# A scratch matmul sequence run before the first feed-forward block, with its own SBUF pool and the accumulator banks

A Trainium2 kernel in Tile, reviewed for correctness before it was run.

## The reference

~~~python
import math
import jax, jax.numpy as jnp
from jax import lax
import numpy as np
D_MODEL = 2048
BATCH = 1
SEQ = 256
DEPTH = 1
DEC_BATCH = 8
DEC_SEQ = 1
PAST_LEN = 2048
PAGE_SIZE = 128
D_MIX = D_MODEL
D_RWKV = D_MIX // 2
D_CONV = D_MIX - D_RWKV
HEAD_DIM = 64
N_HEADS_RWKV = D_RWKV // HEAD_DIM
CONV_GROUP = 64
N_CONV_GROUPS = D_CONV // CONV_GROUP
DECAY_LORA = 64
ICLR_LORA = 64
GATE_LORA = 160
CONV_WIDTH = 31
N_MEM = 256
N_MEM_HEADS = 4
MEM_HEAD_DIM = D_MODEL // N_MEM_HEADS
D_FF = 5632
ALPHA = (2.0 * DEPTH) ** 0.25
BETA = (8.0 * DEPTH) ** -0.25
LN_EPS = 1e-5
GN_EPS = 64e-5
SHIFT_COLS = 3 * D_RWKV + DECAY_LORA + ICLR_LORA + GATE_LORA
IN_COLS = SHIFT_COLS + 2 * D_CONV
SPLITS = [D_RWKV, 2 * D_RWKV, 3 * D_RWKV, 3 * D_RWKV + DECAY_LORA, 3 * D_RWKV + DECAY_LORA + ICLR_LORA]
kernel_name = "hymba_rwkv7_conformer_macaron_deepnorm_step"
def layer_norm(x, g, b, eps=LN_EPS):
    xf = x.astype(jnp.float32)
    mu = jnp.mean(xf, axis=-1, keepdims=True)
    var = jnp.mean(jnp.square(xf - mu), axis=-1, keepdims=True)
    return ((xf - mu) * lax.rsqrt(var + eps) * g.astype(jnp.float32) + b.astype(jnp.float32)).astype(x.dtype)
def swiglu(x, w1, w3, w2):
    return (jax.nn.silu(x @ w1) * (x @ w3)) @ w2
def rwkv7_recurrence(state, r, decay, k, v, kk, a):
    def step(S, inp):
        r_t, w_t, k_t, v_t, kk_t, a_t = inp
        sa = jnp.einsum('bhvk,bhk->bhv', S, -kk_t)
        S = (S * w_t[:, :, None, :]
             + sa[..., None] * (kk_t * a_t)[:, :, None, :]
             + v_t[..., None] * k_t[:, :, None, :])
        y_t = jnp.einsum('bhvk,bhk->bhv', S, r_t)
        return S, y_t
    xs = tuple(jnp.swapaxes(t, 0, 1) for t in (r, decay, k, v, kk, a))
    S, ys = lax.scan(step, state, xs)
    return jnp.swapaxes(ys, 0, 1), S
def parallel_mixer(h, shift_prev, conv_prev, wkv_prev, p):
    B, T, _ = h.shape
    dt = h.dtype
    f32 = jnp.float32
    proj = h @ p['w_in']
    ps, pc = proj[..., :SHIFT_COLS], proj[..., SHIFT_COLS:]
    ps_prev = jnp.concatenate([shift_prev[:, None, :].astype(dt), ps[:, :-1]], axis=1)
    pm = ps + p['mu_shift'] * (ps_prev - ps)
    r, k, v, wd, ad, gd = jnp.split(pm, SPLITS, axis=-1)
    w_log = -jax.nn.softplus(-(p['w0'] + jnp.tanh(wd) @ p['w2_decay']).astype(f32)) - 0.5
    decay = jnp.exp(-jnp.exp(w_log))
    a = jax.nn.sigmoid((p['a0'] + ad @ p['a2_iclr']).astype(f32))
    g = (jax.nn.sigmoid(gd) @ p['g2_gate']).astype(f32)
    rf, kf, vf = r.astype(f32), k.astype(f32), v.astype(f32)
    kk = (kf * p['k_k'].astype(f32)).reshape(B, T, N_HEADS_RWKV, HEAD_DIM)
    kk = kk / jnp.maximum(jnp.linalg.norm(kk, axis=-1, keepdims=True), 1e-12)
    kf = kf * (1.0 + (a - 1.0) * p['k_a'].astype(f32))
    hd = lambda t: t.reshape(B, T, N_HEADS_RWKV, HEAD_DIM)
    rh, kh, vh, wh, ah = hd(rf), hd(kf), hd(vf), hd(decay), hd(a)
    y, wkv_new = rwkv7_recurrence(wkv_prev.astype(f32), rh, wh, kh, vh, kk, ah)
    mu = jnp.mean(y, axis=-1, keepdims=True)
    var = jnp.mean(jnp.square(y - mu), axis=-1, keepdims=True)
    yn = ((y - mu) * lax.rsqrt(var + GN_EPS)).reshape(B, T, D_RWKV)
    yn = yn * p['gn_g'].astype(f32) + p['gn_b'].astype(f32)
    bonus = (jnp.sum(rh * kh * p['r_k'].astype(f32), axis=-1, keepdims=True) * vh).reshape(B, T, D_RWKV)
    o_a = ((yn + bonus) * g).astype(dt)
    u = pc[..., :D_CONV] * jax.nn.sigmoid(pc[..., D_CONV:])
    ubuf = jnp.concatenate([conv_prev.astype(dt), u], axis=1)
    c = lax.conv_general_dilated(ubuf, p['conv_w'], window_strides=(1,), padding='VALID',
                                 dimension_numbers=('NWC', 'WIO', 'NWC'),
                                 feature_group_count=D_CONV) + p['conv_b']
    o_b = jax.nn.silu(layer_norm(c, p['conv_ln_g'], p['conv_ln_b']))
    merged = jnp.concatenate([o_a * p['beta_rwkv'], o_b * p['beta_conv']], axis=-1) @ p['w_out']
    return merged, ps[:, -1], ubuf[:, -(CONV_WIDTH - 1):], wkv_new
def mem_kv(mem, w_mk, w_mv):
    B = mem.shape[0]
    mk = (mem @ w_mk).reshape(B, N_MEM, N_MEM_HEADS, MEM_HEAD_DIM)
    mv = (mem @ w_mv).reshape(B, N_MEM, N_MEM_HEADS, MEM_HEAD_DIM)
    return mk, mv
def mem_attend(h, mk, mv, w_mq, w_mo):
    B, T, _ = h.shape
    q = (h @ w_mq).reshape(B, T, N_MEM_HEADS, MEM_HEAD_DIM)
    s = jnp.einsum('bthd,bshd->bhts', q, mk.astype(h.dtype)).astype(jnp.float32) / math.sqrt(MEM_HEAD_DIM)
    pr = jax.nn.softmax(s, axis=-1).astype(h.dtype)
    o = jnp.einsum('bhts,bshd->bthd', pr, mv.astype(h.dtype)).reshape(B, T, D_MODEL)
    return o @ w_mo
def trunk_layer(x, shift_prev, conv_prev, wkv_prev, mk, mv, p):
    x = layer_norm(ALPHA * x + 0.5 * swiglu(x, p['ffn1_w1'], p['ffn1_w3'], p['ffn1_w2']), p['ln1_g'], p['ln1_b'])
    mix, sh, cv, wkv = parallel_mixer(x, shift_prev, conv_prev, wkv_prev, p)
    x = layer_norm(ALPHA * x + mix, p['ln2_g'], p['ln2_b'])
    x = layer_norm(ALPHA * x + mem_attend(x, mk, mv, p['w_mq'], p['w_mo']), p['ln3_g'], p['ln3_b'])
    x = layer_norm(ALPHA * x + 0.5 * swiglu(x, p['ffn2_w1'], p['ffn2_w3'], p['ffn2_w2']), p['ln4_g'], p['ln4_b'])
    return x, sh, cv, wkv
def setup_inputs(seed: int = 0) -> dict:
    key = jax.random.key(seed)
    ks = iter(jax.random.split(key, 64))
    nrm = lambda shape, s=1.0: jax.random.normal(next(ks), shape, jnp.float32) * s
    gain = lambda n: 1.0 + nrm((DEPTH, n), 0.02)
    bias = lambda n: nrm((DEPTH, n), 0.02)
    L = DEPTH
    d = {}
    d['x_prompt'] = nrm((BATCH, SEQ, D_MODEL))
    d['x_sample'] = nrm((DEC_BATCH, DEC_SEQ, D_MODEL))
    d['mem_prompt'] = nrm((BATCH, N_MEM, D_MODEL))
    d['state_shift'] = nrm((L, DEC_BATCH, SHIFT_COLS))
    d['state_conv'] = nrm((L, DEC_BATCH, CONV_WIDTH - 1, D_CONV), 0.5)
    d['state_wkv'] = nrm((L, DEC_BATCH, N_HEADS_RWKV, HEAD_DIM, HEAD_DIM), 0.5)
    d['cache_mem_k'] = nrm((L, DEC_BATCH, N_MEM, N_MEM_HEADS, MEM_HEAD_DIM))
    d['cache_mem_v'] = nrm((L, DEC_BATCH, N_MEM, N_MEM_HEADS, MEM_HEAD_DIM))
    d['ffn1_w1'] = nrm((L, D_MODEL, D_FF), D_MODEL ** -0.5)
    d['ffn1_w3'] = nrm((L, D_MODEL, D_FF), D_MODEL ** -0.5)
    d['ffn1_w2'] = nrm((L, D_FF, D_MODEL), BETA * D_FF ** -0.5)
    d['ln1_g'] = gain(D_MODEL)
    d['ln1_b'] = bias(D_MODEL)
    d['w_in'] = nrm((L, D_MODEL, IN_COLS), D_MODEL ** -0.5)
    d['mu_shift'] = jax.random.uniform(next(ks), (L, SHIFT_COLS), jnp.float32)
    d['w0'] = jax.random.uniform(next(ks), (L, D_RWKV), jnp.float32, -6.0, -0.5)
    d['w2_decay'] = nrm((L, DECAY_LORA, D_RWKV), 0.1 * DECAY_LORA ** -0.5)
    d['a0'] = nrm((L, D_RWKV), 0.1)
    d['a2_iclr'] = nrm((L, ICLR_LORA, D_RWKV), 0.5 * ICLR_LORA ** -0.5)
    d['g2_gate'] = nrm((L, GATE_LORA, D_RWKV), GATE_LORA ** -0.5)
    d['k_k'] = 0.85 + nrm((L, D_RWKV), 0.05)
    d['k_a'] = 1.0 + nrm((L, D_RWKV), 0.05)
    d['r_k'] = nrm((L, N_HEADS_RWKV, HEAD_DIM), 0.1)
    d['gn_g'] = gain(D_RWKV)
    d['gn_b'] = bias(D_RWKV)
    d['conv_w'] = nrm((L, CONV_WIDTH, 1, D_CONV), CONV_WIDTH ** -0.5)
    d['conv_b'] = bias(D_CONV)
    d['conv_ln_g'] = gain(D_CONV)
    d['conv_ln_b'] = bias(D_CONV)
    d['beta_rwkv'] = gain(D_RWKV)
    d['beta_conv'] = gain(D_CONV)
    d['w_out'] = nrm((L, D_MIX, D_MODEL), BETA * D_MIX ** -0.5)
    d['ln2_g'] = gain(D_MODEL)
    d['ln2_b'] = bias(D_MODEL)
    d['w_mq'] = nrm((L, D_MODEL, D_MODEL), D_MODEL ** -0.5)
    d['w_mk'] = nrm((L, D_MODEL, D_MODEL), D_MODEL ** -0.5)
    d['w_mv'] = nrm((L, D_MODEL, D_MODEL), D_MODEL ** -0.5)
    d['w_mo'] = nrm((L, D_MODEL, D_MODEL), BETA * D_MODEL ** -0.5)
    d['ln3_g'] = gain(D_MODEL)
    d['ln3_b'] = bias(D_MODEL)
    d['ffn2_w1'] = nrm((L, D_MODEL, D_FF), D_MODEL ** -0.5)
    d['ffn2_w3'] = nrm((L, D_MODEL, D_FF), D_MODEL ** -0.5)
    d['ffn2_w2'] = nrm((L, D_FF, D_MODEL), BETA * D_FF ** -0.5)
    d['ln4_g'] = gain(D_MODEL)
    d['ln4_b'] = bias(D_MODEL)
    return d
def reference(x_prompt, x_sample, mem_prompt, state_shift, state_conv, state_wkv, cache_mem_k, cache_mem_v,
              ffn1_w1, ffn1_w3, ffn1_w2, ln1_g, ln1_b, w_in, mu_shift, w0, w2_decay, a0, a2_iclr, g2_gate,
              k_k, k_a, r_k, gn_g, gn_b, conv_w, conv_b, conv_ln_g, conv_ln_b, beta_rwkv, beta_conv, w_out,
              ln2_g, ln2_b, w_mq, w_mk, w_mv, w_mo, ln3_g, ln3_b, ffn2_w1, ffn2_w3, ffn2_w2, ln4_g, ln4_b):
    B = x_prompt.shape[0]
    dt = x_prompt.dtype
    hp, hs = x_prompt, x_sample
    sh_p_all, cv_p_all, wkv_p_all, mk_p_all, mv_p_all = [], [], [], [], []
    sh_s_all, cv_s_all, wkv_s_all = [], [], []
    for l in range(DEPTH):
        p = dict(ffn1_w1=ffn1_w1[l], ffn1_w3=ffn1_w3[l], ffn1_w2=ffn1_w2[l], ln1_g=ln1_g[l], ln1_b=ln1_b[l],
                 w_in=w_in[l], mu_shift=mu_shift[l], w0=w0[l], w2_decay=w2_decay[l], a0=a0[l],
                 a2_iclr=a2_iclr[l], g2_gate=g2_gate[l], k_k=k_k[l], k_a=k_a[l], r_k=r_k[l],
                 gn_g=gn_g[l], gn_b=gn_b[l], conv_w=conv_w[l], conv_b=conv_b[l], conv_ln_g=conv_ln_g[l],
                 conv_ln_b=conv_ln_b[l], beta_rwkv=beta_rwkv[l], beta_conv=beta_conv[l], w_out=w_out[l],
                 ln2_g=ln2_g[l], ln2_b=ln2_b[l], w_mq=w_mq[l], w_mo=w_mo[l], ln3_g=ln3_g[l], ln3_b=ln3_b[l],
                 ffn2_w1=ffn2_w1[l], ffn2_w3=ffn2_w3[l], ffn2_w2=ffn2_w2[l], ln4_g=ln4_g[l], ln4_b=ln4_b[l])
        mk_p, mv_p = mem_kv(mem_prompt, w_mk[l], w_mv[l])
        hp, sh_p, cv_p, wkv_p = trunk_layer(
            hp, jnp.zeros((B, SHIFT_COLS), dt), jnp.zeros((B, CONV_WIDTH - 1, D_CONV), dt),
            jnp.zeros((B, N_HEADS_RWKV, HEAD_DIM, HEAD_DIM), jnp.float32), mk_p, mv_p, p)
        hs, sh_s, cv_s, wkv_s = trunk_layer(
            hs, state_shift[l], state_conv[l], state_wkv[l], cache_mem_k[l], cache_mem_v[l], p)
        sh_p_all.append(sh_p); cv_p_all.append(cv_p); wkv_p_all.append(wkv_p)
        mk_p_all.append(mk_p); mv_p_all.append(mv_p)
        sh_s_all.append(sh_s); cv_s_all.append(cv_s); wkv_s_all.append(wkv_s)
    return (hp, hs,
            jnp.stack(sh_p_all), jnp.stack(cv_p_all), jnp.stack(wkv_p_all),
            jnp.stack(mk_p_all), jnp.stack(mv_p_all),
            jnp.stack(sh_s_all), jnp.stack(cv_s_all), jnp.stack(wkv_s_all))
_first_inputs = setup_inputs
def setup_inputs(seed=0):
    import zlib
    import numpy as np
    out = dict(_first_inputs(seed))
    spreads = {}
    factors = {'w2_decay': 8.0,
     'gn_g': 8.0,
     'gn_b': 8.0,
     'conv_b': 6.285,
     'conv_ln_g': 8.0,
     'conv_ln_b': 8.0,
     'beta_rwkv': 8.0,
     'beta_conv': 8.0,
     'ln2_g': 2.71,
     'ln2_b': 2.815,
     'ln3_g': 2.825,
     'ln3_b': 2.753,
     'ln4_g': 2.835,
     'ln4_b': 2.875}
    for name, (base, spread) in spreads.items():
        noise = np.random.default_rng([zlib.crc32(name.encode()), seed]).standard_normal(out[name].shape)
        drawn = base * np.exp(spread * noise) if base else spread * noise
        out[name] = __import__('jax').numpy.asarray(drawn.astype(out[name].dtype))
    for name, factor in factors.items():
        out[name] = (out[name] * factor).astype(out[name].dtype)
    return out
_narrow_inputs = setup_inputs
def setup_inputs(seed=0):
    out = dict(_narrow_inputs(seed))
    wider = {'r_k': 3.02,
     'gn_g': 4.81,
     'gn_b': 4.69,
     'conv_ln_g': 3.95,
     'conv_ln_b': 3.49,
     'beta_rwkv': 4.84,
     'beta_conv': 3.57,
     'ln4_g': 3.18,
     'ln4_b': 3.19}
    for name, times in wider.items():
        mean = out[name].mean()
        out[name] = (mean + times * (out[name] - mean)).astype(out[name].dtype)
    return out
_drawn_inputs = setup_inputs
def setup_inputs(seed=0):
    import zlib
    import numpy as np
    out = dict(_drawn_inputs(seed))
    spreads = {}
    factors = {}
    for name, (base, spread) in spreads.items():
        noise = np.random.default_rng([zlib.crc32(name.encode()), seed]).standard_normal(out[name].shape)
        drawn = base * np.exp(spread * noise) if base else spread * noise
        out[name] = __import__('jax').numpy.asarray(drawn.astype(out[name].dtype))
    for name, factor in factors.items():
        out[name] = (out[name] * factor).astype(out[name].dtype)
    return out
~~~

## The kernel before

This version passed the check below.

Parts that the change does not touch are left out, as marked.

~~~python
import math
from contextlib import ExitStack
import concourse.bass as bass
import concourse.tile as tile
from concourse import mybir
from concourse.masks import make_identity
F32 = mybir.dt.float32
F32R = mybir.dt.float32r
I32 = mybir.dt.int32
AF = mybir.ActivationFunctionType
ALU = mybir.AluOpType
AX = mybir.AxisListType
PSUM = bass.MemoryType.PSUM
DRAM = bass.MemoryType.DRAM
D = 2048
KD = 16
TP = 256
TB = 8
T = TP + TB
DFF = 5632
ALPHA = 2.0**0.25
EPS = 1e-5
GN_EPS = 64e-5
DECAY = -math.exp(-0.5)
C = 64
NC = TP // C
NP = 2 * NC
BLK = 0.1125 * 3
HS = (slice(0, 64), slice(64, 128))
B = C // 2
QS = tuple(slice(o, o + B) for o in range(0, 128, B))
MANUAL = False
NRAW, NSPLIT = 3, 4
MIX_ORDER = 'l0 p0 k0 r0 v0 h2 h3 k1 r1 v1 p2 k2 r2 h6 v2 h7 k3 r3 v3'
HEAD_PACE, DEC_PACE, OUT_PACE, CONV_PACE, ATT_PACE = 1.0, 0.85, 1.49, 1.0, 1.0
class Side:
    def __init__(self, tc, gen, at, pace=1.0):
        self.tc, self.gen, self.next, self.done, self.pace = tc, gen, at, False, pace
    def step(self, now):
        try:
# ... lines 41 to 43 left out
class Builder:
    def __init__(self, tc, I, O, es):
        self.tc, self.nc, self.I, self.O = tc, tc.nc, I, O
        self.n = 0
        P = lambda name, bufs, **kw: es.enter_context(tc.tile_pool(name=name, bufs=bufs, **kw))
# ... lines 49 to 57 left out
        self.banks()
        self.dram = P("dram", 1, space=DRAM)
        self.t = 0.0
        self.sides = []
        self.plan, self.raws, self.split = [], [], []
        self.nraw = self.nsplit = self.nused = self.nres = 0
    def banks(self, held=0):
        self.mis_stack.close()
        P = lambda name, bufs: self.mis_stack.enter_context(self.tc.tile_pool(name=name, bufs=bufs, space=PSUM))
        self.mis = P("mis", 4 - held)
        self.held = P("held", held) if held else None
    def place(self, pool, *tags):
        for t in tags:
            if isinstance(t, int):
                if t:
                    pool.tile([128, t // 4], F32, tag=self.uid("gap"), name=self.uid("gap"))
            else:
                tag, cols, dt = t
                pool.tile([128, cols], dt, tag=tag, name=self.uid(tag))
    def places(self):
        order = [224]
        for q in range(KD // 2):
            for k in (2 * q, 2 * q + 1):
                order += [(f"xh{k}", T, F32R), (f"xl{k}", T, F32R)]
            order += [(f"y{m}", T, F32) for m in range(4 * q, 4 * q + 4)] if q < KD // 4 else [128]
        self.place(self.act, *order)
    def gate_places(self, pool, first, gap):
        order = [gap]
        for i in range(first, DFF // 256, 2):
            for k in (i, i + 1):
                order += [(f"gh{k}", T, F32R), (f"gl{k}", T, F32R)]
            order.append(128)
        self.place(pool, *order)
    def uid(self, s):
        self.n += 1
        return f"{s}_{self.n}"
    def ct(self, shape, name, dt=F32):
        return self.const.tile(shape, dt, tag=name, name=name)
    def misc(self):
        return self.mis.tile([128, 512], F32, tag="mis", name=self.uid("mis"))
    def t1(self, tag, shape=(128, T), dt=F32, bufs=None):
        kw = {} if bufs is None else {"bufs": bufs}
        return self.tmp.tile(list(shape), dt, tag=tag, name=self.uid(tag), **kw)
    def mt(self, tag, shape=(128, T), dt=F32, bufs=1):
        return self.mx.tile(list(shape), dt, tag=tag, name=self.uid(tag), bufs=bufs)
    def start(self, gen, pace=1.0):
        s = Side(self.tc, gen, self.t, pace)
        self.sides.append(s)
        return s
    def pump(self):
        for s in self.sides:
            while not s.done and s.next <= self.t:
                s.step(self.t)
        self.sides = [s for s in self.sides if not s.done]
    def drive(self, gen):
        for cost in gen:
            self.t += cost
            self.pump()
    def finish(self, *sides):
        for s in sides:
            while not s.done:
                s.step(self.t)
        self.sides = [s for s in self.sides if not s.done]
    def consts(self):
        nc, I = self.nc, self.I
        self.ident = self.ct([128, 128], "ident")
        make_identity(nc, self.ident)
        self.ones = self.ct([128, 128], "ones")
        nc.vector.memset(self.ones, 1.0)
        warm = self.misc()
        for _ in range(WARM):
            nc.tensor.matmul(warm[:, :128], self.ones, self.ones, start=True, stop=True)
        self.eps_t = {}
        for i, e in enumerate((EPS, 4 * EPS, GN_EPS)):
            t = self.ct([128, 1], f"eps{i}")
            nc.vector.memset(t, e)
            self.eps_t[e] = t
    def loaded(self, name, shape):
        t = self.ct(shape, name)
        with self.behind():
            self.nc.sync.dma_start(t, self.I[name])
        return t
    def behind(self):
        return self.tc.issue_after(self.lastraw.ins)
    def hold(self):
        return self.tc.issue_after(self.mark.ins) if self.mark is not None else ExitStack()
    def lnvec(self, n, m):
        c = LN[n] + m
        return self.lnv[:, c : c + 1]
    def split_from(self, src, hi, lo):
        a = self.nc.scalar.activation(hi, src, AF.Copy)
        return a, self.nc.vector.tensor_tensor(lo, src, hi.bitcast(F32), ALU.subtract)
    def xtiles(self):
        hi = [self.act.tile([128, T], F32R, tag=f"xh{k}", name=self.uid("xh")) for k in range(KD)]
        lo = [self.act.tile([128, T], F32R, tag=f"xl{k}", name=self.uid("xl")) for k in range(KD)]
        return hi, lo
    def split_in(self, pool, src, n, hi, lo, between=None, keep=None):
        W = 4
        def load(h):
            t = pool.tile([128, W, T], F32, tag="nat", name=self.uid("nat"), bufs=2)[:, :, :n]
            if keep is not None:
                with self.behind():
                    self.nc.sync.dma_start(t, src[:, W * h : W * h + W])
                self.nc.gpsimd.dma_start(keep[:, W * h : W * h + W], t)
            elif h:
                self.nc.sync.dma_start(t, src[:, W * h : W * h + W])
            else:
                self.nc.sync.dma_start(t[:, :1], src[:, :1])
                between(1, (slice(0, 2),))
                self.nc.sync.dma_start(t[:, 1:], src[:, 1:W])
                between(1, (slice(2, 4),))
            return t
        loaded = [load(0)]
        if between is not None:
            between(EARLY)
        for h in range(KD // W):
# ... lines 174 to 176 left out
            for k in range(W):
                kk = W * h + k
                with self.hold():
                    self.first.append(self.split_from(loaded[h][:, k], hi[kk], lo[kk]))
                yield 1.5
    def load_x(self, pool):
# ... lines 183 to 185 left out
        def some(n=4):
            want = len(self.first) + n
            while len(self.first) < want and next(gen, None) is not None:
                pass
        def ready(k):
            calls[0] += 1
            if calls[0] % 8 == 5:
                some()
        self.first = []
        some(1)
        self.some = some
        self.ready = ready
        return hi, lo
    def fetch(self, ahead=NRAW, parts=(slice(None),)):
        nc = self.nc
        if parts[0].start == 2:
            src, kk, cc = self.plan[0]
            nc.sync.dma_start(
                self.raws[0].rearrange("p (k c) -> p k c", c=cc)[:, parts[0]],
# ... lines 205 to 207 left out
        while self.nraw < len(self.plan) and self.nraw < self.nsplit + ahead:
            src, kk, cc = self.plan[self.nraw]
            raw = self.wraw.tile([128, 1024], F32, tag="raw", name=self.uid("raw"))[:, : kk * cc]
            dst, src = raw.rearrange("p (k c) -> p k c", c=cc), src.rearrange("(k p) c -> p k c", p=128)
# ... lines 212 to 215 left out
    def prepare(self):
        while self.nsplit < len(self.plan) and self.nsplit < self.nused + NSPLIT:
# ... lines 218 to 221 left out
            hi = self.whi.tile([128, 1024], F32R, tag="hi", name=self.uid("whi"))[:, :n]
            lo = self.wlo.tile([128, 1024], F32R, tag="lo", name=self.uid("wlo"))[:, :n]
            with ExitStack() as es:
                if self.nsplit < len(FIRST):
                    for x in self.first[FIRST[self.nsplit]]:
                        es.enter_context(self.tc.issue_after(x.ins))
                for c in (slice(0, n // 2), slice(n // 2, n)) if self.nsplit == 0 else (slice(0, n),):
                    self.pulse = self.split_from(raw[:, c], hi[:, c], lo[:, c])
                    if self.nsplit == 0 and c.start == 0:
# ... lines 231 to 234 left out
    def chunk(self):
        self.prepare()
        i = self.nused
        self.nused += 1
        (hi, lo), (_, kk, cc) = self.split[i], self.plan[i]
        self.split[i] = None
        v = lambda t: t.rearrange("p (k c) -> p k c", c=cc)
        return v(hi), v(lo), kk, cc
    def mm3(self, out, wh, wl, xh, xl, start, stop):
        nc = self.nc
        nc.tensor.matmul(out, wh, xh, start=start, stop=False)
        nc.tensor.matmul(out, wh, xl, start=False, stop=False)
        self.mark = nc.tensor.matmul(out, wl, xh, start=False, stop=stop)
    def newacc(self):
        return self.acc.tile([128, 512], F32, tag="acc", name=self.uid("acc"))
    @staticmethod
    def wide(w, c0, cols, k0=0, nk=KD, ks=None):
        kk = 1024 // cols
        ks = ks or [(k, min(kk, nk - k)) for k in range(0, nk, kk)]
        out = [(w[128 * (k0 + k) : 128 * (k0 + k + n), c0 : c0 + cols], n, cols) for k, n in ks]
        return out, [k + i for k, n in ks for i in range(n)]
    def gemm(self, work, xh, xl, n=T, ready=None):
        nt = [w[0][0][2] // 128 for w in work]
        accs = [[self.newacc() for _ in range(t)] for t in nt]
        ks = work[0][1]
        pos = 0
        for ci in range(len(work[0][0])):
            for a in accs:
                wh, wl, kk, _ = self.chunk()
                for k in range(kk):
                    kx, p = ks[pos + k], pos + k
                    if ready is not None:
                        ready(kx)
                    for m, acc in enumerate(a):
                        sl = slice(128 * m, 128 * m + 128)
                        self.mm3(
                            acc[:, :n], wh[:, k, sl], wl[:, k, sl], xh[kx][:, :n], xl[kx][:, :n], p == 0, p == len(ks) - 1
                        )
                    yield BLK * len(a)
            pos += kk
        return accs
    def center(self, ys):
        nc = self.nc
# ... lines 278 to 281 left out
        ps = self.misc()
        nc.tensor.matmul(ps[:, :T], self.ones, s, start=True, stop=True)
        c = self.t1("lnc", bufs=1)
        nc.scalar.activation(c, ps[:, :T], AF.Copy, scale=1.0 / (128 * len(ys)))
        return c
    def ln_add(self, L, z, pool=None):
# ... lines 288 to 290 left out
        if not L:
            for n, x in (("lns1", z), ("lns2", sq)):
                L.append(self.t1(n, bufs=1) if pool is None else pool.tile([128, TS], F32, tag=n + "w", name=self.uid(n)))
                if pool is not None:
                    nc.gpsimd.memset(L[-1][:, T:], 0.0)
                nc.vector.tensor_copy(L[-1][:, :T], x)
        else:
# ... lines 298 to 300 left out
    def ln_stats(self, L, eps):
        nc = self.nc
        p1, p2 = self.misc(), self.misc()
        nc.tensor.matmul(p1[:, :T], self.ones, L[0], start=True, stop=True)
        nc.tensor.matmul(p2[:, :T], self.ones, L[1], start=True, stop=True)
        mz, v, rs = self.t1("lnmz", bufs=1), self.t1("lnvar", bufs=1), self.t1("lnrs", bufs=1)
        n = 128 * (len(L) - 2)
        nc.scalar.activation(v, p1[:, :T], AF.Square, scale=1.0 / n)
        nc.vector.tensor_scalar(mz, p1[:, :T], 1.0 / n, None, ALU.mult)
# ... lines 310 to 312 left out
    def rsqrt(self, v, eps, rs):
        V = self.nc.vector
        self.fn(rs, v, AF.Ln, bias=self.eps_t[eps])
        self.fn(rs, rs, AF.Exp, scale=-0.5)
        V.scalar_tensor_tensor(v, v, eps, rs, ALU.add, ALU.mult)
        V.scalar_tensor_tensor(v, v, -0.5, rs, ALU.mult, ALU.mult)
        V.scalar_tensor_tensor(rs, v, 1.5, rs, ALU.add, ALU.mult)
    def fn(self, *args, **kw):
        self.tables(TABLES[args[2]])
        with self.tc.issue_after(self.lastfn.ins):
            self.lastfn = self.nc.scalar.activation(*args, **kw)
    def tables(self, name):
        last = self.tc.issue_after(self.lastfn.ins) if self.lastfn is not None else ExitStack()
        with last:
            if name != self.table:
                self.lastfn = self.nc.scalar.preload_act_table_set(name)
# ... lines 329 to 333 left out
    def ln_apply(self, L, name, eps):
# ... lines 335 to 339 left out
        for m, z in enumerate(L[2:]):
# ... lines 341 to 346 left out
            keep = self.dram.tile([128, T], F32, tag=f"keep{m}", name=self.uid("keep"), bufs=2)
# ... lines 348 to 350 left out
    def rawtiles(self):
        t = lambda n, k: self.raw.tile([128, T + 2], F32R, tag=f"{n}{k}", name=self.uid(n))
# ... lines 353 to 383 left out
    def ytiles(self):
        return [self.act.tile([128, T], F32, tag=f"y{m}", name=self.uid("y")) for m in range(KD)]
    def residual(self):
        ys = self.ytiles()
        def gen():
            for y, h, l in zip(ys, *self.xs):
                with self.tc.issue_after(self.pulse[1].ins):
                    self.nc.vector.tensor_tensor(y, h.bitcast(F32), l.bitcast(F32), ALU.add)
                yield 2.0
        return ys, self.start(gen())
    def ffn_plan(self, w1, w3, w2):
        half = DFF // 512
        P = []
# ... lines 397 to 413 left out
    def gated(self, pool, a1, a3):
        nc = self.nc
        V = nc.vector
# ... lines 417 to 423 left out
        nt = lambda tag, n: [pool.tile([128, n], F32, tag=tag, name=self.uid(tag), bufs=2) for _ in a1]
# ... lines 425 to 438 left out
    def ffn(self, pool, P, L=None):
        nc = self.nc
        V = nc.vector
        xh, xl = self.xs
        half = DFF // 512
        P = iter(P)
# ... lines 445 to 453 left out
        L = []
        for h in range(2):
            gh, gl = [], []
            for pr in range(half):
# ... lines 458 to 463 left out
                for m, s in enumerate(self.gated(pool, a1, a3)):
                    i = pr * 2 + m
                    where, h1, l1 = (pool, "gh", "gl") if self.stats is None or i >= KD else (self.act, "xh", "xl")
                    g1 = where.tile([128, T], F32R, tag=f"{h1}{i}", name=self.uid("gh"))
                    g2 = where.tile([128, T], F32R, tag=f"{l1}{i}", name=self.uid("gl"))
# ... lines 469 to 556 left out
    def mixer_plan(self):
        wi = self.I["w_in"][0]
        w = lambda c, n=256: [self.wide(wi, c, n)]
        P = {"l0": [w(3072), w(3232, 128)]}
# ... lines 561 to 575 left out
    def shift(self, acc, idx, out):
        nc = self.nc
        V = nc.vector
# ... lines 579 to 595 left out
    def rw_state(self, g, S):
        nc = self.nc
        V, A = nc.vector, nc.scalar
# ... lines 599 to 639 left out
        L = self.mt("L", (128, NP, C + 1))
# ... lines 641 to 692 left out
        G = S["G"] = self.mt("G", (128, 2, NP, 2, C))
# ... lines 694 to 702 left out
        Q = self.mt("Q", (128, NP, 2, B))
        A.activation(Q, self.qi[:, None].to_broadcast([128, NP, 2, B]), AF.Copy)
        mask = lambda l, o=slice(0, 128): self.lm[o, l, None].to_broadcast([o.stop - o.start, NP, B]).bitcast(I32)
        N = lambda n, c: G[QS[n], n // 2, c, 0, B * (n % 2) : B * (n % 2) + B]
# ... lines 707 to 726 left out
        QT = S["QT"] = self.mt("QT", (128, NP, C))
# ... lines 728 to 764 left out
    def rw_chain(self, g, S):
        nc = self.nc
        V, A = nc.vector, nc.scalar
        mm = nc.tensor.matmul
        v = S["v"]
        UV = S["UV"] = self.mt("UV", (128, 2, NP, C))
# ... lines 771 to 780 left out
        Z = S["Z"] = self.mt("Z", (128, NC + 1, 2, C))
# ... lines 782 to 791 left out
        for c in range(NC):
            W = W0[:, :, c]
# ... lines 794 to 828 left out
    def rw_read(self, g, S):
        nc = self.nc
        V, A = nc.vector, nc.scalar
# ... lines 832 to 863 left out
    def decode_rows(self, g, S):
# ... lines 865 to 871 left out
        self.rows[g] = scr = self.dram.tile([10, 2, TB, C], F32, tag="row", name=self.uid("scr"), bufs=4)
# ... lines 873 to 878 left out
    def spread(self, pool, g, n, i, bufs):
        t = pool.tile([128, TB, C], F32, tag="dbc", name=self.uid("dbc"), bufs=bufs)
# ... lines 881 to 886 left out
    def rw_decode(self, g, S, i):
        nc = self.nc
        V = nc.vector
# ... lines 890 to 910 left out
    def rw_states(self, pool):
        V = self.nc.gpsimd
        for j in range(8):
            g, i = j // 2, j % 2
            st = pool.tile([128, TB, C], F32, tag="st", name=self.uid("st"), bufs=2)
# ... lines 916 to 928 left out
    def rw_out(self, g, S):
        nc = self.nc
        V, A = nc.vector, nc.scalar
# ... lines 932 to 970 left out
    def rw_part(self, n, g, P):
        S = self.S[g]
# ... lines 973 to 986 left out
    def conv_part(self, tiles, P):
# ... lines 988 to 990 left out
        H = 30
# ... lines 992 to 1000 left out
    def conv_tile(self, a, u):
        nc, I = self.nc, self.I
        V = nc.vector
        H = 30
# ... lines 1005 to 1028 left out
    def conv_apply(self, hi, lo):
        nc = self.nc
        V = nc.vector
# ... lines 1032 to 1040 left out
    def out_proj(self, hi, lo, P, ready=None, after=None, each=None):
        V = self.nc.vector
# ... lines 1043 to 1052 left out
        for n, (p, m0, first, last, loads) in enumerate(P):
            (a,) = yield from self.gemm(p, hi, lo, ready=ready)
            more = after is not None and not first
            for m in [m for q in P[n:] for m in q[4]] if more else loads:
                if m not in ys:
                    ys[m] = self.act.tile([128, T], F32, tag=f"y{m}", name=self.uid("y"))
# ... lines 1059 to 1081 left out
    def mixer(self, pool, P):
        nc = self.nc
        self.mx = pool
        H = 30
# ... lines 1086 to 1135 left out
    def mem_rows(self, pool):
        self.mh = [pool.tile([128, TP], F32R, tag=f"mh{k}", name=self.uid("mh")) for k in range(KD)]
        self.ml = [pool.tile([128, TP], F32R, tag=f"ml{k}", name=self.uid("ml")) for k in range(KD)]
        self.mkeep = self.dram.tile([128, KD, TP], F32, tag="mem", name=self.uid("mem"))
# ... lines 1140 to 1148 left out
    def mem_kv(self, unit, dest):
# ... lines 1150 to 1153 left out
        for kc in range(4):
            wh, wl, _, _ = self.chunk()
            for k in range(4):
                kk = 4 * kc + k
                for m in range(2):
# ... lines 1159 to 1162 left out
                    else:
                        self.mm3(out, x[0][:, ms], x[1][:, ms], *w, kk == 0, kk == 15)
                yield 2 * BLK
        t = dest()
# ... lines 1167 to 1169 left out
    def kv_rows(self, o, cg):
        c = slice(256 * cg, 256 * cg + 256)
        return (self.O[o][c] if o == 5 else self.O[o][:, c]).rearrange("(j p) c -> p j c", p=128)
    def att_plan(self, units):
        wq, wo = self.I["w_mq"][0], self.I["w_mo"][0]
        P = dict(q=[[self.wide(wq, 512 * h, 512)] for h in range(4)])
        part = lambda m, ks: [self.wide(wo, 128 * m, 256, ks=ks)]
        ms = range(0, 12, 2)
        P["out"] = [(part(m, ((0, 4), (4, 4), (8, 4))), m, True, False, list(range(0 if m else KD))) for m in ms]
        P["out"] += [(part(m, ((12, 4),)), m, False, True, []) for m in ms]
        P["out"] += [([self.wide(wo, 128 * m, 256)], m, True, True, []) for m in (12, 14)]
        self.plan_add([[u[2]] for u in units[:LN2_UNITS]])
# ... lines 1182 to 1211 left out
    def attention(self, P, units):
# ... lines 1213 to 1226 left out
        self.oh, self.ol = self.xtiles()
        self.kvs = 16 - len(units)
        for h in range(4):
            if self.kvs >= 4 * h + 2:
# ... lines 1231 to 1238 left out
    def softmax(self, ps, p):
        nc = self.nc
        V = nc.vector
# ... lines 1242 to 1249 left out
    def att_prompt(self, h, q):
# ... lines 1251 to 1254 left out
        for tt in range(2):
            ts = slice(128 * tt, 128 * tt + 128)
            ps = self.misc()
            for d in range(4):
                nc.tensor.matmul(ps[:, :TP], q[d][:, ts], kT[:, d], start=d == 0, stop=d == 3)
            p = self.mt("p", (128, TP), bufs=2)
            self.softmax(ps[:, :TP], p)
            yield ATT_GAPS[2]
            ps = self.misc()
            for j in range(2):
                nc.tensor.transpose(ps[:, 128 * j : 128 * j + 128], p[:, 128 * j : 128 * j + 128], self.ident)
            nc.scalar.activation(pT[:, :, ts], ps[:, :TP].rearrange("p (j t) -> p j t", j=2), AF.Copy)
            yield ATT_GAPS[3]
# ... lines 1268 to 1270 left out
        for d in range(4):
            ps = self.misc()
            for j in range(2):
                nc.tensor.matmul(ps[:, :TP], vn[:, j, 128 * d : 128 * d + 128], pT[:, j], start=j == 0, stop=j == 1)
            self.split_from(ps[:, :TP], self.oh[4 * h + d][:, :TP], self.ol[4 * h + d][:, :TP])
            yield 0.7
    def dec_queries(self, h, q):
        nc = self.nc
        ps = self.misc()
        for d in range(4):
            nc.tensor.transpose(ps[:TB, 128 * d : 128 * d + 128], q[d][:, TP:], self.ident)
        qr = self.mt("r8", (TB, 512))
        nc.scalar.activation(qr, ps[:TB], AF.Copy)
        scr = self.dram.tile([TB, 512], F32, tag="qrow", name=self.uid("scr"), bufs=4)
# ... lines 1285 to 1287 left out
    def att_decode(self):
        order = [("k", 0), ("k", 1), ("v", 0), ("k", 2), ("v", 1), ("v", 2), ("k", 3), ("v", 3)]
        items = [(n, h, b) for n, h in order for b in range(TB)]
        keys = [(h, b) for n, h, b in items if n == "k"]
        nc, I = self.nc, self.I
        tiles, qb, pc = [], [], {}
        def load():
            while len(tiles) < len(items) and len(tiles) < self.used + KV_BUFS:
                n, h, b = items[len(tiles)]
                t = self.mt("kv", (128, 2, 512), bufs=KV_BUFS)
                src = I["cache_mem_" + n][0, b, :, h].rearrange("(j s) d -> s j d", s=128)
                nc.gpsimd.dma_start(t, src)
                tiles.append(t)
        def queries(n):
            while len(qb) < min(n, len(keys)) and keys[len(qb)][0] < len(self.scr):
                h, b = keys[len(qb)]
                t = self.mt("qb", (128, 512), bufs=3)
                nc.gpsimd.dma_start(t, self.scr[h][b : b + 1].to_broadcast([128, 512]))
                qb.append(t)
        self.used = nk = 0
        for n, h in order:
            while h >= len(self.scr):
                yield 0.6
            if n == "k":
                sc = self.mt("dsc", (128, 2, TB), bufs=2)
                for b in range(TB):
                    queries(nk + 2)
                    load()
                    with self.tc.issue_after(self.pulse[1].ins):
                        self.dec_score(tiles[self.used], qb[nk], sc, b)
                    nk += 1
# ... lines 1319 to 1321 left out
            else:
                po = self.held.tile([128, 512], F32, tag="po", name=self.uid("po"))
                for b in range(TB):
                    load()
                    with self.tc.issue_after(self.pulse[0].ins):
                        sums = self.dec_value(tiles[self.used], pc[h], po, b)
                    self.used += 1
# ... lines 1329 to 1338 left out
    def dec_softmax(self, sc):
        nc = self.nc
        ps = self.misc()
        for j in range(2):
            nc.tensor.transpose(ps[:TB, 128 * j : 128 * j + 128], sc[:, j], self.ident)
        p = self.mt("p", (128, TP), bufs=2)[:TB]
        self.softmax(ps[:TB, :TP], p)
        yield 1.0
        ps = self.misc()
        for j in range(2):
            nc.tensor.transpose(ps[:, TB * j : TB * j + TB], p[:, 128 * j : 128 * j + 128], self.ident[:TB, :TB])
        pc = self.mt("pc", (128, 2, TB), bufs=3)
        nc.scalar.activation(pc, ps[:, : 2 * TB].rearrange("p (j b) -> p j b", b=TB), AF.Copy)
        yield 0.5
        return pc
    def dec_value(self, v, pc, po, b):
# ... lines 1355 to 1359 left out
        def sums():
            nc.tensor.matmul(po[:TB], self.eye[:, b], vh, start=b == 0, stop=False)
            nc.tensor.matmul(po[:TB], self.eye[:, b], vl, start=False, stop=b == TB - 1)
        return sums
    def dec_out(self, h, po):
# ... lines 1365 to 1370 left out
        for d in range(4):
            nc.tensor.transpose(ps[:, TB * d : TB * d + TB], on[:, 128 * d : 128 * d + 128], self.ident[:TB, :TB])
        for d in range(4):
            self.split_from(ps[:, TB * d : TB * d + TB], self.oh[4 * h + d][:, TP:], self.ol[4 * h + d][:, TP:])
# ... lines 1375 to 1382 left out
    def final_start(self, pool):
        nc = self.nc
        t = lambda tag, *shape, dt=F32: pool.tile(list(shape), dt, tag=tag, name=self.uid(tag))
        raw = t("gbraw", 128, 512)
        self.gb = t("gb", 128, D, dt=F32R)
        self.off = t("off", 128, D)
        nc.gpsimd.memset(raw, 0.0)
        for q in range(4):
            c = slice(512 * q, 512 * q + 512)
            for o in range(0, 128, 32):
                nc.gpsimd.dma_start(raw[o : o + 1], self.I["ln4_g"][:, c])
            nc.gpsimd.dma_start(self.off[:, c], self.I["ln4_b"][:, c].to_broadcast([128, 512]))
            yield 20.0
            with self.tc.issue_after(self.pulse[0].ins):
                nc.scalar.activation(self.gb[:, c], raw, AF.Copy)
            for o in (32, 96):
# ... lines 1399 to 1401 left out
    def final(self, L, pool):
        nc = self.nc
        V = nc.vector
        zs = L[2:]
        mm = nc.tensor.matmul
        t = lambda tag, *shape, dt=F32: pool.tile(list(shape), dt, tag=tag, name=self.uid(tag))
        mean, cols = self.newacc(), self.newacc()
        def turn(q, j, ps):
            n = min(128, T - 128 * j)
            for i in range(4):
                mm(
                    ps[:n, 128 * i : 128 * i + 128], zs[4 * q + i][:, 128 * j : 128 * j + n], self.ident,
                    start=i == 0, stop=False, is_transpose=True,
                )
            return ps
        blocks = [(q, j) for q in range(4) for j in range(2)]
        blocks[7:7] = [(q, 2) for q in range(4)]
        turned = [turn(q, j, self.misc() if q < 2 else self.newacc()) for q, j in blocks[:PRETURN]]
        for i in range(2):
            for j in range(3):
                c = slice(3 * i + j, 3 * i + j + 1)
                mm(cols[:, c], L[i][:, 128 * j : 128 * j + 128], self.ones[:, 0:1], start=True, stop=True)
        mm(mean[:, :T], self.ones, L[0][:, :T], start=True, stop=True)
        mr = t("mr", 128, T, dt=F32R)
        nc.scalar.activation(mr, mean[:, :T], AF.Copy, scale=-1.0 / D)
        lo = mr[64:128]
        V.scalar_tensor_tensor(lo, mean[64:128, :T], -1.0 / D, lo.bitcast(F32), ALU.mult, ALU.subtract)
        m, v, rs = t("cm", 128, 6), t("cv", 128, 3), t("crs", 128, 3)
        V.tensor_scalar(m, cols[:, :6], 1.0 / D, None, ALU.mult)
        V.tensor_tensor(v, m[:, :3], m[:, :3], ALU.mult)
        V.tensor_tensor(v, m[:, 3:], v, ALU.subtract)
        self.rsqrt(v, 4 * EPS, rs)
        res = [self.results(), self.results()]
        dec = [r[:TB, 512 * i : 512 * i + 512] for r in res for i in range(2)]
        outs = []
        for n, (q, j) in enumerate(blocks):
            m = min(128, T - 128 * j)
            ts, fs = slice(128 * j, 128 * j + m), slice(512 * q, 512 * q + 512)
            ps = (turned[n] if n < PRETURN else turn(q, j, self.newacc() if j < 2 else self.misc()))[:m]
            mm(ps, mr[:, ts], self.gb[:, fs], start=False, stop=True)
            col = rs[:m, j : j + 1]
            if j < 2:
                if not outs:
                    r = self.results()
                    outs = [r[:, :512], r[:, 512:]]
                o = outs.pop(0)
                V.scalar_tensor_tensor(o, ps, col, self.off[:, fs], ALU.mult, ALU.add)
                nc.sync.dma_start(self.O[0][0, ts, fs], o)
            elif q < 3:
                nc.scalar.activation(dec[q], ps, AF.Copy, scale=col)
                nc.gpsimd.tensor_tensor(dec[q], dec[q], self.off[:m, fs], ALU.add)
            else:
                V.scalar_tensor_tensor(dec[q], ps, col, self.off[:m, fs], ALU.mult, ALU.add)
        for h in range(2):
            nc.sync.dma_start(self.O[1][:, 0, 1024 * h : 1024 * h + 1024], res[h][:TB])
    def results(self):
        i, self.nres = self.nres, self.nres + 1
        if 2 <= i < 5:
            o = self.wraw.tile([128, 1024], F32, tag="raw", name=self.uid("res"))
        else:
            o = (self.whi, self.wlo)[i % 2].tile([128, 1024], F32R, tag=("hi", "lo")[i % 2], name=self.uid("res"))
            o = o.bitcast(F32)
        return o
PRETURN = 5
RAW, RENORM = 2, 0.6
GAPS = 128, 224, 96, 128
TS = 384
LASTCOLS = [(1536, 256), (1792, 128), (1920, 128)]
CONV_GAP = 2.5
TABLES = {
    AF.Ln: "natural_log_exp_and_others",
    AF.Exp: "natural_log_exp_and_others",
    AF.Sigmoid: "sigmoid_and_others",
    AF.Tanh: "sigmoid_and_others",
    AF.Silu: "silu_and_others",
}
EARLY = 2
WARM = 8
FIRST = 0, 3, 3
LOAD = 7.8
KV_GAPS = 3.0, 1.5
OUT_PARTS = ((0, [0, 1, 2, 3, 8, 9, 10, 11]), (8, []), (12, [12, 13, 14, 15]))
FLUSH = 3.5, 1.72
ATT_GAPS = 1.24, 2.0, 3.5, 0.6
VBUFS = 2
LN_PACE = 2.4, 1.46
LN1_UNITS, LN2_UNITS, KV_BUFS = 4, 3, 5
def chained(wait, gen):
    yield wait
    yield from gen
def program(tc, I, O):
    with ExitStack() as es:
        b = Builder(tc, I, O, es)
        b.consts()
        b.mark = b.xkeep = b.stats = b.lastfn = b.table = None
        P1 = b.ffn_plan(I["ffn1_w1"][0], I["ffn1_w3"][0], I["ffn1_w2"][0])
        units = b.mem_plan()
        b.plan_add([[u[2]] for u in units[:LN1_UNITS]])
        PX = b.mixer_plan()
        PA = b.att_plan(units[LN1_UNITS:])
        P2 = b.ffn_plan(I["ffn2_w1"][0], I["ffn2_w3"][0], I["ffn2_w2"][0])
        with tc.tile_pool(name="mem", bufs=1) as mpool:
            b.place(mpool, GAPS[0])
            with tc.tile_pool(name="ffn1", bufs=1) as pool:
                b.gate_places(pool, 0, GAPS[1])
                b.xs = b.load_x(mpool)
                def ffn1():
                    g = b.ffn(pool, P1)
                    n = 0
                    while True:
                        try:
                            c = next(g)
                        except StopIteration as e:
                            b.L = e.value
                            return
                        n += 1
                        if n == 100:
                            b.lnv = b.loaded("lnv", [128, 8 * KD])
                            b.start(b.mixer_consts())
                        if n == 300:
                            b.start(b.mem_rows(mpool))
                        yield c
                b.drive(ffn1())
                b.start(b.ln_apply(b.L, "ln1", 4 * EPS), LN_PACE[0])
                for u in units[:LN1_UNITS]:
                    b.drive(b.mem_kv(u, lambda: mpool.tile([128, 2, 256], F32, tag="mo", name=b.uid("mo"), bufs=1)))
                b.finish(*b.sides)
        mix = ExitStack()
        pool = mix.enter_context(tc.tile_pool(name="mix", bufs=1))
        y = b.ytiles()
        b.oa, b.cc = y[:8], y[8:]
        b.drive(b.mixer(pool, PX))
        att = ExitStack()
        def after():
            mix.close()
            b.raw = es.enter_context(tc.tile_pool(name="raw", bufs=1))
            for k in range(KD):
                b.place(b.raw, 128 if k else GAPS[2], (f"rh{k}", T + 2, F32R), (f"rl{k}", T + 2, F32R))
            b.att_start(att.enter_context(tc.tile_pool(name="att", bufs=1)))
        b.drive(b.mixer_out(PX, after))
        b.start(b.ln_apply(b.L, "ln2", EPS), LN_PACE[1])
        rest = units[LN1_UNITS:]
        b.kv_early(units[:LN1_UNITS])
        for u in rest[:LN2_UNITS]:
            b.drive(b.mem_kv(u, b.kv_dest(u)))
        b.finish(*b.sides)
        b.drive(b.attention(PA, rest[LN2_UNITS:]))
        b.drive(b.att_out(PA))
        att.close()
        b.banks()
        with tc.tile_pool(name="ffn2", bufs=1) as pool:
# ... lines 1553 to 1560 left out
def build(tc, I, O):
    if MANUAL:
        with tc.manual_schedule():
            program(tc, I, O)
    else:
        program(tc, I, O)
LNS = ["ln1_g", "ln1_b", "ln2_g", "ln2_b", "ln3_g", "ln3_b", "ln4_g", "ln4_b"]
LN = {n: KD * i for i, n in enumerate(LNS)}
MVS = ["w0", "a0", "k_k", "k_a", "r_k", "gn_g", "gn_b", "conv_b", "conv_ln_g", "conv_ln_b", "beta_rwkv", "beta_conv"]
MV = {"mu": 0, **{n: 27 + 8 * i for i, n in enumerate(MVS)}}
MVN = 27 + 8 * len(MVS)
SAME = [
# ... lines 1573 to 1575 left out
OUTS = [
# ... lines 1577 to 1579 left out
def layout(inputs):
    import numpy as np
    inputs = {n: np.asarray(a) for n, a in inputs.items()}
    tiles = lambda a: a.reshape(-1, 128, a.shape[-1]).swapaxes(0, 1)
    cols = lambda a: a.reshape(-1, 128).T
    shifted = lambda a: np.concatenate([a[:3328], a[3232:]])
    a = {n: inputs[n] for n in SAME}
    a["x"] = tiles(np.concatenate([inputs["x_prompt"][0], inputs["x_sample"][:, 0]]).T)
# ... lines 1588 to 1596 left out
def restore(o):
    import numpy as np
    last = o[2].swapaxes(0, 1).reshape(27 * 128, TB + 1)
    last = np.concatenate([last[:3328], last[-32:]]).T
# ... lines 1601 to 1605 left out
def kernel(**inputs):
    import numpy as np
    import concourse.bacc as bacc
    from concourse.bass_utils import run_bass_kernel_spmd
    nc = bacc.Bacc("TRN2", target_bir_lowering=False, num_devices=1)
    arrays, I = {}, {}
    for name, a in layout(inputs).items():
        arrays["in_" + name] = a
        I[name] = nc.dram_tensor("in_" + name, a.shape, mybir.dt.from_np(a.dtype), kind="ExternalInput").ap()
    O = [nc.dram_tensor(f"out_{i}", s, F32, kind="ExternalOutput").ap() for i, s in enumerate(OUTS)]
    with tile.TileContext(nc) as tc:
        build(tc, I, O)
    r = run_bass_kernel_spmd(nc, [arrays], core_ids=[0])
    return tuple(np.ascontiguousarray(a) for a in restore([r.results[0][f"out_{i}"] for i in range(len(OUTS))]))
~~~

## The change

The change adds `ladder`, a fixed sequence of matmuls on a constant-filled scratch tile that runs once before the first feed-forward block. It repeats the kernel's real stream of high and low float32r products at several SBUF address offsets, widths and operand orders, separated by short stalls. It then interleaves other matmul shapes, so that the cost of each can be read from a trace. The layer's own computation is left as it was, and the scratch pool closes before the `ffn1` pool opens.

~~~diff
--- before.py
+++ after.py
@@ -99,8 +99,62 @@
         kw = {} if bufs is None else {"bufs": bufs}
         return self.tmp.tile(list(shape), dt, tag=tag, name=self.uid(tag), **kw)
     def mt(self, tag, shape=(128, T), dt=F32, bufs=1):
         return self.mx.tile(list(shape), dt, tag=tag, name=self.uid(tag), bufs=bufs)
+    def ladder(self, pool):
+        nc = self.nc
+        mm = nc.tensor.matmul
+        z = pool.tile([128, 12900], F32R, tag="lad", name="lad")
+        f = z.bitcast(F32)
+        nc.vector.memset(f[:, :6400], 0.75)
+        nc.gpsimd.memset(f[:, 6400:], 0.75)
+        accs = [self.newacc() for _ in range(4)]
+        X = 8192
+        sl = lambda o, n: z[:, o : o + n]
+        def large(u, n, count, first=0, order=0):
+            j = 0
+            for c in range(2):
+                for w in range(2):
+                    s = 2 * c + w
+                    for k in range(4):
+                        kk = 4 * c + k
+                        uh, ul = u[kk % len(u)]
+                        h = X + 576 * kk + uh // 4
+                        l = X + 576 * kk + 264 + (ul - 32) % 256 // 4
+                        for m in range(2):
+                            wh = sl(1024 * s + 256 * k + 128 * m, 128)
+                            wl = sl(4096 + 1024 * s + 256 * k + 128 * m, 128)
+                            a = accs[2 * w + m][:, :n]
+                            t = ((wh, h), (wh, l), (wl, h)) if order == 0 else ((wh, h), (wl, h), (wh, l))
+                            for wt, x in t:
+                                if first <= j < first + count:
+                                    mm(a, wt, sl(x, n), start=True, stop=True)
+                                j += 1
+        def stall():
+            nc.vector.memset(f[:, 0:8], 0.75)
+        for u, n, order, wait in LADDER:
+            if wait:
+                stall()
+            large(u, n, 96, 0, order)
+        a = accs[0]
+        b16 = f[:, 0:512].bitcast(mybir.dt.bfloat16)
+        H = (slice(0, 64), slice(64, 128))
+        small = (
+            lambda: mm(a[:, :264], f[:, :128], f[:, X : X + 264], start=True, stop=True),
+            lambda: mm(a[:8], z[:, :8], z[:, X : X + 512], start=True, stop=True),
+            lambda: mm(a[:, :264], z[0:64, :128], z[0:64, X : X + 264], start=True, stop=True),
+            lambda: mm(a[:, :264], z[64:128, :128], z[64:128, X : X + 264], start=True, stop=True),
+            lambda: mm(a[:64, :264], z[:, :64], z[:, X : X + 264], start=True, stop=True),
+            lambda: mm(a[:, :264], b16[:, :128], b16[:, 256:520], start=True, stop=True),
+            lambda: [mm(a[o, :64], f[p, :64], f[p, X : X + 64], start=True, stop=True) for _ in range(2) for p in H for o in H],
+            lambda: mm(a[:64, :64], z[0:64, :64], z[0:64, X : X + 64], start=True, stop=True),
+            lambda: [mm(a[:, :64], f[:, :128], f[:, X : X + 64], start=True, stop=True) for _ in range(4)],
+        )
+        stall()
+        for fn in small:
+            large(U0, 264, 24)
+            fn()
+        large(U0, 264, 24)
     def start(self, gen, pace=1.0):
         s = Side(self.tc, gen, self.t, pace)
         self.sides.append(s)
         return s
@@ -1462,8 +1516,16 @@
             o = (self.whi, self.wlo)[i % 2].tile([128, 1024], F32R, tag=("hi", "lo")[i % 2], name=self.uid("res"))
             o = o.bitcast(F32)
         return o
 PRETURN = 5
+U0 = ((224, 32),)
+LADDER = (
+    (U0, 264, 0, True), (((224, 0), (32, 64)), 264, 0, True), (U0, 264, 0, False), (((224, 0),), 264, 0, True),
+    (((0, 32),), 264, 0, True), (((0, 0),), 264, 0, True), (((64, 96),), 264, 0, True), (((128, 128),), 264, 0, True),
+    (((96, 160),), 264, 0, True), (((192, 224),), 264, 0, True), (((128, 192),), 264, 0, True),
+    (U0, 264, 1, True), (((0, 0),), 264, 1, True), (U0, 256, 0, True), (((0, 0),), 256, 0, True),
+    (((128, 128),), 256, 0, True), (U0, 266, 0, True), (((0, 0),), 266, 0, True),
+)
 RAW, RENORM = 2, 0.6
 GAPS = 128, 224, 96, 128
 TS = 384
 LASTCOLS = [(1536, 256), (1792, 128), (1920, 128)]
@@ -1501,8 +1563,10 @@
         PA = b.att_plan(units[LN1_UNITS:])
         P2 = b.ffn_plan(I["ffn2_w1"][0], I["ffn2_w3"][0], I["ffn2_w2"][0])
         with tc.tile_pool(name="mem", bufs=1) as mpool:
             b.place(mpool, GAPS[0])
+            with tc.tile_pool(name="lad", bufs=1) as pool:
+                b.ladder(pool)
             with tc.tile_pool(name="ffn1", bufs=1) as pool:
                 b.gate_places(pool, 0, GAPS[1])
                 b.xs = b.load_x(mpool)
                 def ffn1():
~~~

## The check

The check is the build for the chip, then a run in the instruction-level simulator with its race detector on. The run must end, and the outputs must be finite and agree with the reference within bounds. The ways it can end:

A. it passes
B. a data race: two accesses to the same memory (SBUF, PSUM or DRAM) that nothing orders, a PSUM bank conflict among them
C. a semaphore race: a wait that different increments can meet, or an increment or clear that is not ordered with a wait and can change what the wait sees
D. deadlock or hang: instructions wait on each other for ever, whether the build finds the cycle, the simulator stops, or the run times out
E. NaN or inf turns up in an output or on the way
F. wrong values: finite, but they differ from the reference by more than the check allows
G. a read of memory that was never written or still holds another tile's data, or an access out of bounds
H. the build refuses the kernel: no space, an operand or instruction that the hardware rules do not allow, or a check of the builder such as low-precision accumulation
I. the chip stops the program with an error

## The review, before the run

**Bounds of the scratch tile.** `z` has 12900 columns.
- Weights end at 4096 + 1024·3 + 256·3 + 128 + 128 = 8192, which is exactly `X`.
- The largest `h` is 8192 + 576·7 + 56 = 12280, and with n = 266 it ends at 12546.
- The largest `l` is 12224 + 264 + 56 = 12544 (`ul` = 0 gives 224 // 4 = 56), and with 266 columns it ends at 12810.
- The M = 8 case reads `X` to `X + 512`, which is inside.

**Initialisation.** The memsets cover `[:6400]` and `[6400:]`, so every column is written before use. As bf16, 0.75 splits into 0x0000 and 0x3F40, both finite. A full product is 128 · 0.5625 = 72, so no NaN or inf arises.

**PSUM.** Four `newacc()` tiles are taken, and `large` first writes them in the order 0, 1, 2, 3. `ffn` already holds four accumulators for `a1` and `a3`, so four slots exist. No output exceeds 512 fp32 columns, which is one bank. Every matmul has `start=True, stop=True`, so no group stays open to lose its written-bits. Nothing reads these banks. The first `gemm` gets its accumulators only after the scratch tiles are released, and its first matmul starts with `p == 0`.

**Ordering on z.** Only `stall()` rewrites `z` after the fill. It writes `f[:, 0:8]` through a bitcast of the same tile. It therefore waits for earlier PE reads of the first weight block, and the next `large` waits for it. Tile generates both dependencies. The ladder's matmuls depend only on memsets and accumulator slots, never on later weight or `x` loads, so no cycle can form. `self.mark` is not set here, so `hold()` behaves as before.

**Space.** `z` takes 51600 bytes per partition. The pool closes before `ffn1` opens at the same level. `ffn1` alone places 44 tiles of 1056 bytes plus 1408 + 224 bytes of gaps, 48096 in all. That is less than the 51600 bytes of `z`, but the scratch tile probably fits. The omitted lines prevent an exact sum.

**Reuse of the space.** The `ffn1` tiles must wait for the release of `lad`, which follows its last reader.

**Row and column tiles.** The case `for p in H for o in H` sends two row tiles to the same partitions and columns of one bank, with nothing between them except PE order. The Trainium skill's PSUM page says that concurrent writes from different row tiles to one bank and quadrant collide on silicon. Here the check is the simulator with its race detector, and one engine's matmuls are issued in program order. This is a real weakness for a chip run and a small risk for this check.

**Operand rules.** Widths are even and starts are aligned. Float32r with M = 8 and N = 512 resembles `dec_value`. The halves `z[0:64]` and `z[64:128]` start at legal row positions. `b16` needs a bitcast that doubles the last dimension, which is contiguous.

**Least trusted place.** `f = z.bitcast(F32)` is filled by `nc.vector.memset(f[:, :6400], 0.75)`, and the matmuls then read `z` as float32r. Elsewhere, the visible float32r operands (`hi`, `lo`, `gb`, `mr`) are written by instructions whose output is float32r. A builder rule that the producer of a float32r operand must write float32r would refuse this. No line shown establishes such a rule, and 0.75 is exact in any rounding.

**Numerics and length.** No real buffer receives scratch data. The sequence adds 18·96 + 10·24 = 1968 matmuls plus 19 small ones, which is modest beside the two feed-forward blocks.

Chances: A 66%, B 6%, C 1%, D 3%, E 1%, F 1%, G 2%, H 19%, I 1%.

Forecast: A.

## The result

The version failed with a data race.

~~~text
PsumBankConflict: PSUM bank conflict (core 0): PE WRITE(acc_62_166) and the earlier PE WRITE(acc_62_166) both use PSUM bank 0, partitions 0-31, and nothing orders them: the earlier instruction is PE instruction #1811 and engine PE is only synchronized with PE instructions through #1642. PSUM collision: two Tensor Engine matmuls from different row tiles (stationary operands at SBUF partitions 0 and 64, tiling mode 64x128) write the same PSUM bank quadrant (partitions 0-127 and 0-127) without ordering. The PE array runs different row tiles of one tiling mode concurrently; on trn2 this is NRT error 1004 (PSUM_COLLISION) at 4 or more fp32 columns per matmul and silently wrong sums at 1-2 columns. Order the two with a semaphore wait, or put them on different banks. (neuron-cc's scheduler fences such pairs, in a pass concourse does not run; Tile serializes the accesses to each PSUM bank.)
Prior Instruction I-1990 :  PE Matmult out=[dt.float32@acc_62_166_set:[[512, 128], [1, 264]]] in=[dt.float32r@lad_163_set+8192:[[12900, 64], [1, 264]], dt.float32r@lad_163_set:[[12900, 64], [1, 128]]] start_tensor_calc=True stop_tensor_calc=True tile_size=(64, 128) tile_position=(0, 0) 
Current Instruction I-2015 :  PE Matmult out=[dt.float32@acc_62_166_set:[[512, 128], [1, 264]]] in=[dt.float32r@lad_163_set+833792:[[12900, 64], [1, 264]], dt.float32r@lad_163_set+825600:[[12900, 64], [1, 128]]] start_tensor_calc=True stop_tensor_calc=True tile_size=(64, 128) tile_position=(64, 0) 
~~~

## The repair

A later version passed the same check. Against the failing version:

~~~diff
--- before.py
+++ after.py
@@ -130,29 +130,30 @@
                                     mm(a, wt, sl(x, n), start=True, stop=True)
                                 j += 1
         def stall():
             nc.vector.memset(f[:, 0:8], 0.75)
         for u, n, order, wait in LADDER:
             if wait:
                 stall()
             large(u, n, 96, 0, order)
         a = accs[0]
+        b = [self.misc() for _ in range(4)]
         b16 = f[:, 0:512].bitcast(mybir.dt.bfloat16)
         H = (slice(0, 64), slice(64, 128))
         small = (
             lambda: mm(a[:, :264], f[:, :128], f[:, X : X + 264], start=True, stop=True),
             lambda: mm(a[:8], z[:, :8], z[:, X : X + 512], start=True, stop=True),
-            lambda: mm(a[:, :264], z[0:64, :128], z[0:64, X : X + 264], start=True, stop=True),
-            lambda: mm(a[:, :264], z[64:128, :128], z[64:128, X : X + 264], start=True, stop=True),
+            lambda: mm(b[0][:, :264], z[0:64, :128], z[0:64, X : X + 264], start=True, stop=True),
+            lambda: mm(b[1][:, :264], z[64:128, :128], z[64:128, X : X + 264], start=True, stop=True),
             lambda: mm(a[:64, :264], z[:, :64], z[:, X : X + 264], start=True, stop=True),
             lambda: mm(a[:, :264], b16[:, :128], b16[:, 256:520], start=True, stop=True),
-            lambda: [mm(a[o, :64], f[p, :64], f[p, X : X + 64], start=True, stop=True) for _ in range(2) for p in H for o in H],
-            lambda: mm(a[:64, :64], z[0:64, :64], z[0:64, X : X + 64], start=True, stop=True),
+            lambda: [mm(b[2 + i][o, :64], f[p, :64], f[p, X : X + 64], start=True, stop=True) for _ in range(2) for i, p in enumerate(H) for o in H],
+            lambda: mm(b[0][:64, :64], z[0:64, :64], z[0:64, X : X + 64], start=True, stop=True),
             lambda: [mm(a[:, :64], f[:, :128], f[:, X : X + 64], start=True, stop=True) for _ in range(4)],
         )
         stall()
         for fn in small:
             large(U0, 264, 24)
             fn()
         large(U0, 264, 24)
     def start(self, gen, pace=1.0):
         s = Side(self.tc, gen, self.t, pace)
~~~

## Which parts matter

Each of these was run through the same check:

- only the part of the repair at lines 139 to 139 (from `b16 = f[:, 0:512].bitcast(mybir.dt.bfloat16)`) of the failing version: failed with a data race, as before

## Why

**The pair.** The two instructions in the message can be identified from the code. Both write 128 partitions and 264 columns of the same accumulator from a 64-row stationary operand.

The current instruction reads `lad_163_set+833792`, and 64 · 12900 + 8192 = 833792, so its moving operand is `z[64:128, X : X + 264]`. The prior one reads offset 8192, which is `z[0:64, X : X + 264]`. They are these entries of `small`:

- `lambda: mm(a[:, :264], z[0:64, :128], z[0:64, X : X + 264], start=True, stop=True),`
- `lambda: mm(a[:, :264], z[64:128, :128], z[64:128, X : X + 264], start=True, stop=True),`

K = 64 and the start partitions 0 and 64 put them at row positions 0 and 64 of the array. Both targets are `a = accs[0]`, so two row tiles of one tiling mode write one PSUM bank in all four quadrants.

**Why nothing orders them.** Between the two, the loop `for fn in small:` issues `large(U0, 264, 24)`, which is 24 full-height matmuls. The names I-1990 and I-2015 are 25 apart, which agrees. Twelve of the 24 write `accs[0]` too, but the detector does not count them as a fence. It wants a wait.

The instruction numbers fit. There are 8 warm-up matmuls and 18 · 96 = 1728 in `LADDER`. Three bursts of 24 and two single matmuls follow, which is 1810, so the first half-height matmul is #1811.

The last wait is the final `stall()`. It rewrites `f[:, 0:8]`, so it waits for the last matmuls that read the first weight block. Those are j = 0 and 1 of the last `LADDER` row: 8 + 17 · 96 + 2 = 1642. That is the #1642 of the message. No wait follows, so #1811 is unordered against the second half-height matmul.

**The repair.** `b = [self.misc() for _ in range(4)]` supplies four more banks, and the next two edits use two of them. The row-0 matmul goes to `b[0]` and the row-64 matmul to `b[1]`. This removes the reported conflict at its root, since the two row tiles no longer share a bank.

The seventh entry, `for p in H for o in H`, has the same shape in the 64-row, 64-column mode: each `o` half is written by both row halves `p`. The repair gives each row half its own bank, `b[2 + i]`. By the rule in the message this pair would be reported in its turn, but the run stopped earlier, so that is not run.

The single `z[0:64, :64]` matmul moves to `b[0]`, which holds only row tile 0. In the failing version it followed row-64 writes to `a[0:64]`. Once those have moved to `b[1]` and `b[3]`, nothing visible requires this edit as well. Leaving it on `a` is not run.

**What the runs decide.** The allocation line alone failed as before. The new banks do nothing until the matmuls are redirected. No run separates the redirected lines from each other.

The message says "Tile serializes the accesses to each PSUM bank", yet no wait stood between these two writes by the same engine. Why none was emitted is not settled.

## On a chip

The reported pair is separated by 24 full-height matmuls, and the Trainium skill's page "TensorE: Matmul & The Clock Gate" says matmuls start and complete in program order, so harm from that pair on a chip is not shown. The `for p in H for o in H` entry issues its row tiles almost back to back into one bank. The skill's page "PSUM — Partial Sum Buffer" says such writes raise error 1004 at four or more fp32 columns, and these have 64, so that entry would probably raise the error there. By the same page the program still runs to its end and returns that status.

## The review in hindsight

The review named the mechanism and then set it aside. Its step was: "Here the check is the simulator with its race detector, and one engine's matmuls are issued in program order." It assumed, without support, that the detector accepts PE issue order between row tiles. The PSUM rule it had just cited says that software must synchronise different row tiles, so a detector that models PSUM conflicts could well enforce it. B still received only 6%.

It also applied the rule to one entry only. For the two single half-height matmuls it wrote "The halves `z[0:64]` and `z[64:128]` start at legal row positions" and stopped there. Both lines name `a[:, :264]` as output, so the same bank from rows 0 and 64 was readable in the code.

The ordering paragraph did not ask about waits between writes to one accumulator. Asking which wait lies between those two matmuls would have shown that the last one is the `stall()` before the loop.

Its least trusted place, the float32r fill, did no harm: the build went through and the run reached these matmuls.

## What to carry to other kernels

When a change adds matmuls whose operands start at partition 64 as well as 0, list for each PSUM bank which row tiles write it. Two row tiles of one tiling mode on the same bank and quadrant need a wait or an explicit drain between them, or separate banks. Issue order on the tensor engine does not satisfy this checker, nor do full-height matmuls issued between the two. Allocating extra banks changes nothing until the outputs are redirected to them.
